# A change to a kernel

A Trainium2 kernel in raw Bass. Each change is traced through the code before it is run; then its result is given, and at the end why.

## The inputs

From the reference program:

~~~python
D_MODEL = 1024
BATCH = 1
SEQ = 1024
DEPTH = 1
DEC_BATCH = 8
DEC_SEQ = 8
PAST_LEN = 512
PAGE_SIZE = 128
DA_HEADS = 4
DA_HD = 64
DA_VD = 2 * DA_HD
DA_WIDTH = DA_HEADS * DA_VD
DA_QK = DA_HEADS * 2 * DA_HD
RW_HEADS = 8
RW_HD = 64
RW_WIDTH = RW_HEADS * RW_HD
RW_W_RANK = 64
RW_A_RANK = 64
RW_G_RANK = 128
RW_PROJ = 3 * RW_WIDTH + RW_W_RANK + RW_A_RANK + RW_G_RANK
RW_GN_EPS = 64e-5
MIX_WIDTH = DA_WIDTH + RW_WIDTH
IN_PROJ = 2 * DA_QK + DA_WIDTH + RW_PROJ
PEER_HEADS = 8
PEER_NKEYS = 128
PEER_EXPERTS = PEER_NKEYS * PEER_NKEYS
PEER_KD = 128
PEER_TOPK = 16
PEER_CHUNK = 128
ROPE_THETA = 10000.0
Q_BLOCK = 128
NORM_EPS = 1e-6
NEG_INF = -1e30
kernel_name = 'hybrid_diffattn_rwkv7_peer_step'
~~~

The reference program's inputs, by name, type and shape:

~~~text
x_prompt: float32 [1, 1024, 1024]
x_sample: float32 [8, 8, 1024]
cache_k: float32 [1, 40, 128, 4, 128]
cache_v: float32 [1, 40, 128, 4, 128]
state_wkv: float32 [1, 8, 8, 64, 64]
state_shift: float32 [1, 8, 1792]
page_table: int32 [8, 4]
attn_norm: float32 [1, 1024]
w_in: float32 [1, 1024, 3328]
w_out: float32 [1, 1024, 1024]
da_lambda_q1: float32 [1, 64]
da_lambda_k1: float32 [1, 64]
da_lambda_q2: float32 [1, 64]
da_lambda_k2: float32 [1, 64]
da_subln: float32 [1, 128]
rw_mu: float32 [1, 1792]
rw_w0: float32 [1, 512]
rw_w_up: float32 [1, 64, 512]
rw_a0: float32 [1, 512]
rw_a_up: float32 [1, 64, 512]
rw_g_up: float32 [1, 128, 512]
rw_k_k: float32 [1, 512]
rw_k_a: float32 [1, 512]
rw_r_k: float32 [1, 8, 64]
rw_ln_w: float32 [1, 512]
rw_ln_b: float32 [1, 512]
ffn_norm: float32 [1, 1024]
peer_wq: float32 [1, 1024, 2048]
peer_sub_keys: float32 [1, 8, 2, 128, 128]
peer_u: float32 [1, 16384, 1024]
peer_v: float32 [1, 16384, 1024]
final_norm: float32 [1024]
~~~

## The kernel

This version passes the check below. Parts that the changes do not touch are left out, as marked.

~~~python
from contextlib import ExitStack
import numpy as np
import concourse.bass as bass
from concourse import mybir
F32 = mybir.dt.float32
U32 = mybir.dt.uint32
I32 = mybir.dt.int32
ALU = mybir.AluOpType
ACT = mybir.ActivationFunctionType
AX_X = mybir.AxisListType.X
P = 128
D = 1024
KD = D // P
SEQ = 1024
PT = SEQ // P
NT = PT + 1
ROWS = NT * P
# ... lines 18 to 48 left out
            carry(self.eng, self.carrier)
class Mem:
    def __init__(self, nc, ctx, tag):
        self.nc, self.ctx, self.tag, self.sems = nc, ctx, tag, []
    def sb(self, name, shape, dt=F32):
        return self.ctx.enter_context(self.nc.sbuf_tensor(f"{self.tag}_{name}", shape, dt))
    def ps(self, name, shape, dt=F32):
        return self.ctx.enter_context(self.nc.psum_tensor(f"{self.tag}_{name}", shape, dt))
    def sem(self, name, from_zero=False):
        sem = self.nc.alloc_semaphore(f"{self.tag}_{name}")
        if not from_zero:
            self.sems.append(sem)
        return sem
    def prime(self):
        engines = (self.nc.sync, self.nc.gpsimd, self.nc.tensor, self.nc.scalar, self.nc.vector)
        for n, s in enumerate(self.sems):
            engines[n % 5].sem_inc(s, ONE)
        self.nc.all_engine_barrier()
def carry(eng, carrier):
    eng.sem_inc(carrier, 1)
def rows(t, n=P):
    return bass.ds(t * P, n)
def in_projection(nc, T):
    return
def attention(nc, T):
    return
def time_mixing(nc, T):
    return
# ... lines 77 to 83 stand in the diff
QUART = D // 4
PER = NJ * PH
W = RW
NPAIR = RH // 2
LEVELS = 6
SLEVELS = 3
KEYS = PAST + ST
IG = 512
NG = (IN + IG - 1) // IG
NQ, NV = 2 * QK // IG, (2 * QK + H * VD) // IG
CW = 2 * QW
NC = PH * QW // CW
MOST = 4
NU = NG * NT
PASSES = ((0,), (1, 2, 3, 4), (5, 6, 7, 8))
UNITS = tuple((t, n) for tiles in PASSES for n in range(NG) for t in tiles)
def turns_after(g):
    t, n = UNITS[g]
    if g < NG - 1:
        return [(g // 2 + 1, g % 2)]
    early = {(1, 0): [(4, 0)], (2, 0): [(4, 1)], (1, NG - 1): [(5, 0)], (2, NG - 1): [(5, 1), (6, 0)],
             (3, NG - 1): [(6, 1)], (5, 0): [(7, 0), (7, 1)], (6, 0): [(8, 0), (8, 1)]}
    return early.get((t, n), [])
def fold_order():
    order = [("T", 0, 0), ("T", 0, 1)]
    for c in range(1, 2 * PH):
        order += [("T", c, 0), ("T", c, 1), ("R", c - 1, 0), ("R", c - 1, 1)]
    return tuple(order + [("R", 2 * PH - 1, 0), ("R", 2 * PH - 1, 1)])
FOLD = fold_order()
def projection_steps():
    steps = [("turn", 0, 0), ("turn", 0, 1)]
    for g in range(NU):
# ... lines 116 to 186 left out
def rows_of(t):
    return P if t < LAST else SROWS
def peer(nc, T):
    slots = [(t, j, h) for t in range(NT) for j in range(NJ if t < LAST else NJ // 2) for h in range(PH)]
# ... lines 191 to 239 left out
        half = FOLD[u][2]
        return half, sum(1 for v_ in FOLD[:u + 1] if v_[2] == half)
    def last_of(load):
        return max(g for g in range(NU) if load_of(g) == load)
# ... lines 244 to 251 left out
    hn_rows = nc.dram_tensor("scratch_hn_rows", (ROWS, D), F32, kind="Internal").ap()
# ... lines 253 to 256 left out
    with ExitStack() as ctx:
        m = Mem(nc, ctx, "pe")
        ident = m.sb("ident", [P, P])
        st = m.sb("st", [P, 24])
# ... lines 261 to 263 left out
        by8 = m.sb("by8", [P, NJ])
# ... lines 265 to 268 left out
        gateT = m.sb("gateT", [P, 2, PH, NJ])
        idx = m.sb("idx", [P, 2, PH * NJ], U32)
        dot = m.sb("dot", [P, NBUF])
        gelu = m.sb("gelu", [P, NBUF])
# ... lines 273 to 300 left out
        cum = m.sb("cum", [P, P])
        cum_x = m.sb("cum_x", [P, P])
        tot = m.sb("tot", [P, SB])
        tri = m.sb("tri", [P, 2, CH])
        lev = m.sb("lev", [P, LEVELS, CH])
        state = m.sb("state", [P, NPAIR, RD])
        Sp = m.sb("Sp", [P, NPAIR, 2, RD])
        ep = m.sb("ep", [P, NPAIR, SB])
        hs = m.sb("hs", [P, 8, RH])
        causal = m.sb("causal", [P, P])
        subln = m.sb("subln", [P, VD])
        lam = m.sb("lam", [P, 4])
        sums = m.sb("sums", [P, 2])
        top2 = m.sb("top2", [P, 2])
        mx = m.sb("mx", [P, 2])
        inv = m.sb("inv", [P, 4])
        hst = m.sb("hst", [P, 4, H])
        with ExitStack() as early:
            e = Mem(nc, early, "ip")
            ip_w = e.sb("w", [P, 2, KD, IG])
            ip_xT = e.sb("xT", [P, MOST, KD, P])
            ip_o = e.sb("o", [P, 2, 3, IG])
            ip_turn = e.sb("turn", [P, 2, 512])
            mu = e.sb("mu", [P, RP])
            e.sb("hold_hnR", [P, 2 * P])
            ip_x = e.sb("x", [P, D])
            ip_rope = e.sb("rope", [P, MOST, 4, 32])
            ip_g = e.sb("g", [P, KD])
# ... lines 329 to 335 stand in the diff
            e = Mem(nc, early, "at")
            kT = e.sb("kT", [P, H, SEQ])
            vs = e.sb("v", [P, PT, H * VD])
        with ExitStack() as early:
            e = Mem(nc, early, "wk")
            keys = e.sb("keys", [P, PH, 2, NK])
            wqT = e.sb("wqT", [P, 2, D])
            e.sb("hold_v", [P, H * VD])
            wkc = e.sb("wkc", [P, 2, KD, NK])
        with ExitStack() as early:
            e = Mem(nc, early, "tm")
            big = e.sb("big", [P, NPAIR, SB, CH])
            sstate = e.sb("sstate", [P, NPAIR, SB, RD])
            seq_of = e.sb("seq_of", [P, SB, CH])
            seq_row = e.sb("seq_row", [P, SB])
        with ExitStack() as early:
            e = Mem(nc, early, "at")
            kp = [e.sb(f"kp{i}", [P, NPAGE, QK]) for i in range(2)]
            vp = [e.sb(f"vp{i}", [P, NPAGE, H * VD]) for i in range(2)]
        m.sb("old_keys", [P, 2 * H * SEQ])
        ip_xs = [ip_x[:], vs[:, PT - 2:PT, :].rearrange("p a b -> p (a b)")]
        with ExitStack() as early:
            e = Mem(nc, early, "tm")
            ps = e.sb("ps", [P, RP])
            with ExitStack() as inner:
                p = Mem(nc, inner, "tm").sb("p", [P, RP])
            with ExitStack() as inner:
                i_ = Mem(nc, inner, "tm")
# ... lines 364 to 369 left out
                R_ = i_.sb("R", [P, W])
# ... lines 371 to 403 left out
        with ExitStack() as early:
            e = Mem(nc, early, "op")
            op_mT = e.sb("mT", [P, KD, P])
            op_h = e.sb("h", [P, D])
            op_gf = e.sb("gf", [P, D])
            op_hn = e.sb("hn", [P, D])
        m.sb("small_part", [P, 4 * D])
# ... lines 411 to 444 left out
        with ExitStack() as early:
            w_out = Mem(nc, early, "op").sb("w", [P, KD, D])
# ... lines 447 to 449 left out
        m.sb("large_part", [P, 8 * D])
# ... lines 451 to 455 left out
        B = m.ps("B", [P, 4, 512])
# ... lines 457 to 460 left out
        tm_const_in = m.sem("tm_const_in")
        set_up = m.sem("set_up")
        dve_chain = m.sem("dve_chain")
        gathered = [m.sem(f"gathered{b}") for b in range(NBUF)]
        f = sems("fg", """hn_in y_in gy_in pick_ready hnR_done hnR_ready gl_ready dotted gelu_done Z_ready v_used out_taken
            y_squared y_summed y_root y_ready y_stored""")
        c = sems("tk", """sc_read best_read below_ready exp_done idxE_ready idx_turned idx_ready gateE_ready gate_turned
            gate_ready""")
        ip = sems("ip", "summed squared scaled turned xT done rotated copied split mu_in shift_in shifted shift_stored zero_in")
        ip_rope_in = [m.sem(f"ip_rope_in{i}") for i in range(MOST)]
        ip_w_in = [m.sem(f"ip_w_in{i}") for i in range(2)]
        ip_x_in = [m.sem(f"ip_x_in{i}") for i in range(2)]
        ip_stored = [m.sem(f"ip_stored{i}") for i in range(2)]
        wk = sems("wk", "keys_in done")
        wk_stored = [m.sem(f"wk_stored{i}") for i in range(2)]
        wk_out = [m.sem(f"wk_out{i}") for i in range(2)]
        s = sems("tm", """act_part dve_part p_in sstate_in lo_turned lora_done cum_done turned copied
            paired masked ml_ready x_done x_copied y_done t_ready sp_ready r_done r_copied sa_done sa_copied yy_done
            st_done state_ready big_ready y_centered y_squared y_sum y_root out_ready state_stored""")
        at = sems("at", """k_in q_in v_in lam_dots lam_exp turned copied scored
            max_ready exp_done A_ready A_turned AT_ready pv_done o_copied o_squared o_sums o_root o_ready
            page_in pidx_ready sconst_in kp_turned kp_copied ATs_done ATs_copied pickw_ready oT_copied""")
        kp_in = [m.sem(f"at_kp_in{i}") for i in range(2)]
        vp_in = [m.sem(f"at_vp_in{i}") for i in range(2)]
        vnew_in = [m.sem(f"at_vnew_in{i}") for i in range(2)]
        w_out_in = [m.sem(f"op_w_out_in{i}") for i in range(2)]
        op = sems("op", """h_in gf_in turned copied summed added h_stored squared root hn_ready
# ... lines 488 to 493 stand in the diff
                    for x in range(4)]
        def stored_of(units, i):
            return sum(48 if n >= NV else 16 for _, n in UNITS[i:units:2])
        def split_of(units):
            return sum(1 for _, n in UNITS[:units] if n >= NV)
        @block.sync
        def _(sp):
            def project_stored(units):
                for i in range(2):
                    sp.wait_ge(ip_stored[i], stored_of(units, i))
            def load_w(i):
                name, n = loads[i]
                cn = cols_of(n) if name == "w_in" else IG
                at_ = n * IG
                sp.dma_start(ip_w[:, i % 2, :, 0:cn], T[name].rearrange("(k p) n -> p k n", p=P)[:, :, at_:at_ + cn]
                             ).then_inc(ip_w_in[i % 2], 16)
            def load_x(t):
                sp.dma_start(ip_xs[t % 2], T["x"][rows(t), :]).then_inc(ip_x_in[t % 2], 16)
            def load_rope(t):
                sp.dma_start(ip_rope[:, t % MOST], T["rope"][rows(t), :, :]).then_inc(ip_rope_in[t % MOST], 16)
            def store_unit(g):
                t, n = UNITS[g]
                cn = cols_of(n)
                if n < NQ:
                    sp.wait_ge(ip["rotated"], rotated_of(g + 1))
                    sp.dma_start(T["q" if n == 0 else "k_all"][rows(t), :], ip_o[:, g % 2, 0, :]
                                 ).then_inc(ip_stored[g % 2], 16)
# ... lines 521 to 523 left out
                sp.dma_start(T["v_all"][rows(t), :] if n < NV else T["p_all"][rows(t), at_],
                             ip_o[:, g % 2, 0, 0:cn]).then_inc(ip_stored[g % 2], 16)
                if n >= NV:
                    sp.wait_ge(ip["split"], split_of(g + 1))
                    sp.dma_start(moved_rows[1 + t * P:1 + (t + 1) * P, at_], ip_o[:, g % 2, 1, 0:cn]
                                 ).then_inc(ip_stored[g % 2], 16)
                    sp.dma_start(kept_rows[rows(t), at_], ip_o[:, g % 2, 2, 0:cn]).then_inc(ip_stored[g % 2], 16)
# ... lines 531 to 579 left out
            def load_p(t):
                project_stored(last_unit(t) + 1)
                R = rows_of(t)
                if t < LAST:
                    sp.dma_start(p[:], kept_rows[rows(t), :]).then_inc(s["p_in"], 16)
# ... lines 585 to 597 left out
            def mix_in_time(t):
                for k in tm_labels(t):
                    if k == 2:
                        if t:
                            sp.wait_ge(op["scores_done"], NC * t)
                        sp.dma_start(at_k[:], T["k_all"][rows(t), :]).then_inc(at["k_in"], 16)
                        sp.dma_start(mix[:, 0:QK], T["q"][rows(t), :]).then_inc(at["q_in"], 16)
                        if t == 1:
                            fold_stored()
                        if t < LAST:
                            sp.dma_start(vs[:, t, :], T["v_all"][rows(t), :]).then_inc(at["v_in"], 16)
# ... lines 609 to 639 left out
                    for b in range(SB):
                        if k - SB_STEPS * b == 11 and b + 2 < SB:
                            sp.wait_ge(at["pv_done"], PT * H + b + 1)
                            load_new(b + 2)
                    yield
                for k in range(5):
                    yield
            def project_out(t):
                R = rows_of(t)
                def load_wk(c_):
                    if t == 0 and c_ == 0:
                        fold_stored()
                    sp.dma_start(wkr[:, c_ % 2].rearrange("p c k n -> p c (k n)"), wk_rows[c_]
                                 ).then_inc(wk_in[c_ % 2], 16)
                for k in range(OP_STEPS):
                    if k == 0:
                        sp.wait_ge(at["o_ready"], t + 1)
                        if t == LAST:
                            load_w_out(0)
                            load_w_out(1)
                        sp.dma_start(op_h[0:R], T["x"][rows(t, R), :]).then_inc(op["h_in"], 16)
                        sp.dma_start(op_gf[:], T["ffn_norm"].partition_broadcast(P)).then_inc(op["gf_in"], 16)
                    if k == 14:
                        sp.wait_ge(op["summed"], 2 * t + 2)
                        load_wk(0)
                        load_wk(1)
                    if k == 15:
# ... lines 667 to 674 stand in the diff
                    if k == 25 and t == 1:
                        sp.wait_ge(ip["summed"], NT)
                        load_hn(0)
# ... lines 678 to 695 stand in the diff
                    sp.dma_start(gy[32 * x:32 * x + 32, :],
                                 T["final_norm"][x * QUART:(x + 1) * QUART].partition_broadcast(32)).then_inc(f["gy_in"], 16)
            def load_y(t):
                n = 4 if t < LAST else 2
                sp.wait_ge(op["h_stored"], 16 * (t + 1))
                for x, src in enumerate(quarters(T["h"], t)):
                    sp.dma_start(y[32 * x:32 * x + 32, 0:n, :], src).then_inc(f["y_in"], 16)
            def store_y(t):
                n = 4 if t < LAST else 2
                sp.wait_ge(f["y_ready"], t + 1)
                for x, dst in enumerate(quarters(T["y_all"], t)):
                    sp.dma_start(dst, y[32 * x:32 * x + 32, 0:n, :]).then_inc(f["y_stored"], 16)
            def slot(n):
                t, k = n // PER, n % PER
                if n == 0:
                    project_stored(NU)
                    load_y(0)
                if t and k == 4:
                    load_gy(t)
                if t and k == 20:
                    store_y(t - 1)
# ... lines 717 to 724 stand in the diff
            sp.wait_ge(s["state_stored"], 32)
        @block.gpsimd
        def _(pool):
            nc.gpsimd.memset(eps[:, 0:1], EPS).then_inc(set_up, 1)
            nc.gpsimd.memset(eps[:, 1:2], GN_EPS).then_inc(set_up, 1)
            nc.gpsimd.memset(Z[:], 0.0).then_inc(set_up, 1)
            nc.gpsimd.memset(Sp[:], 0.0).then_inc(set_up, 1)
            nc.gpsimd.memset(state[:], 0.0).then_inc(set_up, 1)
            nc.gpsimd.memset(wa_0[:], 0.0).then_inc(set_up, 1)
            nc.gpsimd.memset(ones[:], 1.0).then_inc(set_up, 1)
            def constants():
                pool.wait_ge(ip["done"], 1)
                for n, name in enumerate(("da_lambda_q1", "da_lambda_k1", "da_lambda_q2", "da_lambda_k2")):
                    pool.dma_start(lam_in[:, n, :], T[name].partition_broadcast(P)).then_inc(const_in, 16)
                pool.dma_start(causal[:], T["causal"]).then_inc(const_in, 16)
                pool.dma_start(subln[:], T["da_subln"].partition_broadcast(P)).then_inc(const_in, 16)
                pool.dma_start(iota[:], T["iota16"].partition_broadcast(P)).then_inc(const_in, 16)
                pool.dma_start(mu[:], T["rw_mu"].partition_broadcast(P)).then_inc(ip["mu_in"], 16)
                pool.dma_start(p[0:SB, :], T["shift"]).then_inc(ip["shift_in"], 16)
                none = T["x"][ROWS - 2:ROWS, :].rearrange("a b -> (a b)").unsqueeze(0)
                pool.dma_start(moved_rows[0:1, :], none[:, 0:RP]).then_inc(ip["zero_in"], 16)
                pool.dma_start(keys[:], T["sub_keys"]).then_inc(wk["keys_in"], 16)
                pool.dma_start(wa_0[0:1, :], T["rw_w0"].unsqueeze(0)).then_inc(tm_const_in, 16)
                pool.dma_start(wa_0[64:65, :], T["rw_a0"].unsqueeze(0)).then_inc(tm_const_in, 16)
                for n in vec:
                    pool.dma_start(vec[n][:], T["rw_" + n].partition_broadcast(P)).then_inc(tm_const_in, 16)
                pool.dma_start(wa_up[0:64, :], T["rw_w_up"]).then_inc(tm_const_in, 16)
# ... lines 752 to 800 left out
            def slot(n):
                t, j, h = slots[n]
                b = n % NBUF
                if n == 0:
                    for i in range(2):
                        pool.wait_ge(ip_stored[i], stored_of(NU, i))
                if n == begin(t):
                    pool.wait_ge(c["idx_ready"], t + 1)
                if n >= NBUF:
                    pool.wait_ge(f["v_used"], n - NBUF + 1)
                pool.indirect_dma_start(buf[b][:], None, T["experts"], bass.IndirectOffsetOnAxis(
                    ap=idx[:, t % 2, h * NJ + j:h * NJ + j + 1], axis=0)).then_inc(gathered[b], 16)
            run(slot, {"ip": project, "tm": mix_in_time, "at": attend, "op": project_out, "topk": topk})
        @block.tensor
        def _(pe):
# ... lines 816 to 881 left out
            def mix_in_time(t):
                if t == 0:
                    pe.wait_ge(tm_const_in, 16 * TM_CONSTS_IN)
                for t in (t,):
                    R, smp = rows_of(t), int(t == LAST)
# ... lines 887 to 1121 left out
                pe.wait_ge(at["oT_copied"], SB)
                for h in range(H):
                    last = nc.tensor.transpose(B[0:SROWS, 0, h * P:(h + 1) * P], oT[:, h, :], ident[:])
                last.then_inc(at["pv_done"], 1)
                for _ in range(5):
                    yield
            def project_out(t):
                R = rows_of(t)
                for k in range(OP_STEPS):
                    if k == 4:
                        pe.wait_ge(at["o_ready"], t + 1)
                        for n in range(KD):
                            last = nc.tensor.transpose(B[:, n // 4, n % 4 * P:n % 4 * P + R], mix[0:R, n * P:(n + 1) * P],
                                                       ident[0:R, 0:R])
                            if n % 4 == 3:
                                last.then_inc(op["turned"], 1)
                    if 6 <= k < 14:
                        half, n0 = (k - 6) // 4, (k - 6) % 4 * 2
                        if n0 == 0:
                            pe.wait_ge(op["copied"], 2 * t + 2)
                        if half == 0 and n0 in (0, 4):
                            pe.wait_ge(w_out_in[n0 // 4], 16 * (t + 1))
                        for n in (n0, n0 + 1):
                            last = nc.tensor.matmul(B[0:R, 2 + half, :], op_mT[:, n, 0:R], w_out[:, n, half * 512:(half + 1) * 512], start=(n == 0),
                                                    stop=(n == KD - 1))
                        if n0 == 6:
                            last.then_inc(op["summed"], 1)
# ... lines 1149 to 1155 stand in the diff
                    if 19 <= k < 19 + 3 * NC and (k - 19) % 3 < 2:
                        n_, q_ = (k - 19) // 3, (k - 19) % 3
                        if q_ == 0:
                            pe.wait_ge(op["hnT"], 2 * t + 2)
                            pe.wait_ge(wk_in[n_ % 2], 16 * (2 * t + n_ // 2 + 1))
                        for n in range(4 * q_, 4 * q_ + 4):
                            last = nc.tensor.matmul(B[0:R, n_, :], mix[:].rearrange("p (k t) -> p k t", k=KD)[:, n, 0:R],
                                                    wkr[:, n_ % 2, :, n, :], start=(n == 0), stop=(n == KD - 1))
                        if q_ == 1:
                            last.then_inc(op["scores_done"], 1)
                    yield
            def topk(t):
                for k in range(TOPK_STEPS):
                    if k == TOPK_STEPS - 3:
                        pe.wait_ge(c["idxE_ready"], t + 1)
                        if t == 0:
                            pe.wait_ge(ip["xT"], 2 * NT)
                        pe.wait_ge(f["y_root"], max(t - 1, 0))
                        for h in range(PH):
                            last = nc.tensor.matmul(psW[:, h * NJ:(h + 1) * NJ], spread[:, h].rearrange("p i k -> p (i k)"),
                                                    by8[:], start=True, stop=True)
                        last.then_inc(c["idx_turned"], 1)
                    if k == TOPK_STEPS - 2:
                        pe.wait_ge(c["idx_ready"], t + 1)
                        pe.wait_ge(c["gateE_ready"], t + 1)
                        for h in range(PH):
                            last = nc.tensor.matmul(psW[:, PER + h * NJ:PER + (h + 1) * NJ],
                                                    spread[:, h].rearrange("p i k -> p (i k)"), by8[:], start=True, stop=True)
                        last.then_inc(c["gate_turned"], 1)
                    yield
# ... lines 1186 to 1196 stand in the diff
                nc.tensor.matmul(psW[:, 0:4], mod32[:].rearrange("p x r -> p (x r)"), st[:, 4:8],
                                 start=True, stop=True).then_inc(f["y_summed"], 1)
            def v_sum(n):
                t, j, h = slots[n]
                if n == begin(t):
                    pe.wait_ge(f["out_taken"], t)
                pe.wait_ge(f["Z_ready"], n + 1)
                turn = j % 4
                for x in range(4):
                    last = nc.tensor.matmul(psO[32 * x:32 * x + 32, j // 4, :], Z[:, n % NZ, 24 - 8 * turn:56 - 8 * turn],
                                            buf[n % NBUF][:, D + x * QUART:D + (x + 1) * QUART],
                                            start=(turn == 0 and h == 0), stop=False, skip_group_check=True)
                last.then_inc(f["v_used"], 1)
            def slot(n):
                t, j, h = slots[n]
                if n == 0:
                    repeat_hn(0, 0)
                    repeat_hn(0, 1)
                if h in (2, 5) and n - h + PH < TOTAL:
                    repeat_hn(n // PH + 1, (h - 2) // 3)
                if n >= SUM_LAG:
                    v_sum(n - SUM_LAG)
                if t and n == begin(t) + 8:
                    sum_y(t - 1)
            run(slot, {"ip": project, "tm": mix_in_time, "at": attend, "op": project_out, "topk": topk})
            for n in range(TOTAL - SUM_LAG, TOTAL):
                v_sum(n)
            sum_y(LAST)
        @block.scalar
        def _(act):
            act.wait_ge(set_up, 7)
            def project(part):
                for i in range(*part):
                    kind, g, q_ = IP[i - 1] if 1 <= i <= len(IP) else ("end", 0, 0)
                    if kind == "turn" and q_ == 1:
                        act.wait_ge(ip["turned"], 2 * g + 2)
                        nc.scalar.activation(ip_xs[g % 2], ip_xs[g % 2], ACT.Square, accum_out=ip_r[:, 0, g:g + 1]
                                             ).then_inc(ip["summed"], 1)
                        act.wait_ge(ip["summed"], g + 1)
                        nc.scalar.activation(ip_r[:, 1, g:g + 1], ip_r[:, 0, g:g + 1], ACT.Sqrt, bias=eps[:, 0:1],
                                             scale=1.0 / D).then_inc(ip["squared"], 1)
                    if kind == "unit" and q_ == 1 and UNITS[g][1] >= NQ:
                        t, n = UNITS[g]
                        act.wait_ge(ip["done"], g + 1)
                        act.wait_ge(ip_stored[g % 2], stored_of(g, g % 2))
# ... lines 1242 to 1259 left out
            def mix_in_time(t):
                for t in (t,):
                    R, smp = rows_of(t), int(t == LAST)
                    G = 1 if smp else 2
                    NL = SLEVELS if smp else LEVELS
                    for k in tm_labels(t):
# ... lines 1266 to 1274 left out
                        if k == 7:
                            act.wait_ge(s["dve_part"], ND * t + KK_SCALED)
                            nc.scalar.activation(e_in[0:R], kk[0:R], ACT.Square).then_inc(s["act_part"], 1)
# ... lines 1278 to 1322 left out
                        if k == 61:
                            act.wait_ge(s["y_centered"], t + 1)
                            nc.scalar.activation(R_[0:R], yc[0:R], ACT.Square).then_inc(s["y_squared"], 1)
# ... lines 1326 to 1330 left out
            def attend(t):
# ... lines 1332 to 1334 left out
                for t in (t,):
                    n = (t + 1) * P
                    for k in range(AT_STEPS):
                        h, kh = (k - 7) // 8, (k - 7) % 8
                        u = t * H + h
                        if 7 <= k < 39:
                            if kh == 2:
                                for cc in range(2):
                                    act.wait_ge(at["max_ready"], 2 * u + cc + 1)
                                    nc.scalar.activation(prob[:, cc, 0:n], B[:, 2 * cc:2 * cc + 2, :].rearrange(
                                        "p b k -> p (b k)")[:, 0:n], ACT.Exp, bias=mx[:, cc:cc + 1],
                                        accum_out=sums[:, cc:cc + 1]).then_inc(at["exp_done"], 1)
# ... lines 1347 to 1358 left out
            def square(t, R):
                act.wait_ge(at["o_copied"], H * min(t + 1, PT) + (1 if t == LAST else 0))
                nc.scalar.activation(at_sq[t == LAST][0:R], mix[0:R, 0:H * VD], ACT.Square).then_inc(at["o_squared"], 1)
# ... lines 1362 to 1365 left out
            def attend_sample():
                for k in range(SB_LEAD):
                    yield
                for k in range(SB_STEPS * (SB - 1) + SB_LONG):
                    for b in range(SB):
# ... lines 1371 to 1376 left out
                        if kb == 6:
                            act.wait_ge(at["max_ready"], 2 * PT * H + b + 1)
                            act.wait_ge(at["ATs_done"], b)
                            nc.scalar.activation(sprob[:, 0:PAST], B[:, 2, :], ACT.Exp, bias=mx[:, 0:1], accum_out=sums[:, 0:1])
                            nc.scalar.activation(sprob[:, PAST:KEYS], B[:, 3, 0:ST], ACT.Exp, bias=mx[:, 0:1],
                                                 accum_out=sums[:, 1:2]).then_inc(at["exp_done"], 1)
                        if kb == 11:
                            act.wait_ge(at["pv_done"], PT * H + b + 1)
                            nc.scalar.activation(oT[:, :, b * ST:(b + 1) * ST],
                                                 B[:, 0, 0:H * ST].rearrange("p (h t) -> p h t", h=H),
                                                 ACT.Copy).then_inc(at["oT_copied"], 1)
                    yield
                for k in range(5):
                    if k == 0:
                        act.wait_ge(at["pv_done"], PT * H + SB + 1)
                        nc.scalar.activation(mix[0:SROWS, 0:H * VD], B[0:SROWS, 0, :],
                                             ACT.Copy).then_inc(at["o_copied"], 1)
                        square(LAST, SROWS)
                    if k == 2:
                        root(LAST, SROWS)
                    yield
            def project_out(t):
                R = rows_of(t)
                for k in range(OP_STEPS):
                    if k == 5:
                        for half in range(2):
                            act.wait_ge(op["turned"], 2 * t + half + 1)
                            nc.scalar.activation(op_mT[:, 4 * half:4 * half + 4, 0:R],
                                                 B[:, half, :].rearrange("p (k t) -> p k t", k=4)[:, :, 0:R],
# ... lines 1406 to 1412 stand in the diff
                                             scale=1.0 / D).then_inc(op["root"], 1)
                    if k == 18:
                        for half in range(2):
                            act.wait_ge(op["hn_turned"], 2 * t + half + 1)
                            nc.scalar.activation(mix[:].rearrange("p (k t) -> p k t", k=KD)[:, 4 * half:4 * half + 4, 0:R],
                                                 B[:, half, :].rearrange("p (k t) -> p k t", k=4)[:, :, 0:R],
                                                 ACT.Copy).then_inc(op["hnT"], 1)
                    if k >= 21 and k % 3 == 0 and (k - 21) // 3 < NC:
                        n_ = (k - 21) // 3
                        act.wait_ge(op["scores_done"], NC * t + n_ + 1)
                        if t:
                            act.wait_ge(c["sc_read"], PH * (t - 1) + 2 * n_ + 2)
                        nc.scalar.activation(scores[0:R, 2 * n_:2 * n_ + 2, :].rearrange("p h n -> p (h n)"), B[0:R, n_, :],
                                             ACT.Copy).then_inc(op["sc_copied"], 1)
                    yield
            def topk(t):
                for k in range(TOPK_STEPS):
                    if k == TOPK_STEPS - 5:
                        act.wait_ge(c["below_ready"], t + 1)
                        nc.scalar.activation(best[:], best[:], ACT.Exp).then_inc(c["exp_done"], 1)
                    yield
            def make_pick(g_):
                j = slots[g_ * PH][1]
                act.wait_ge(f["hnR_done"], 2 * g_)
                nc.scalar.activation(pick[:], ident[:, 8 * j:8 * j + 8].unsqueeze(2).broadcast_to([P, 8, TOPK]),
                                     ACT.Copy).then_inc(f["pick_ready"], 1)
            def repeat_hn(g_, half):
                act.wait_ge(f["hnR_done"], 2 * g_ + half + 1)
                if g_ >= 2 and half == 0:
                    act.wait_ge(f["dotted"], (g_ - 1) * PH)
                nc.scalar.activation(hnR[:, g_ % 2, half * 512:(half + 1) * 512], psH[:], ACT.Copy).then_inc(f["hnR_ready"], 1)
            def norm_y(t):
                G = 4 if t < LAST else 2
                act.wait_ge(f["out_taken"], t + 1)
                for n in range(4):
                    act.wait_ge(f["y_squared"], 4 * t + n)
                    nc.scalar.activation(junk, y[:, min(n, G - 1), :], ACT.Square, accum_out=st[:, 4 + n:5 + n]
                                         ).then_inc(f["y_squared"], 1)
            def root_y(t):
                act.wait_ge(f["y_summed"], t + 1)
                nc.scalar.activation(st[:, 8:12], psW[:, 0:4], ACT.Sqrt, bias=eps[:, 0:1],
                                     scale=1.0 / D).then_inc(f["y_root"], 1)
            def gate(n):
                col, h = n % NBUF, slots[n][2]
                act.wait_ge(f["dotted"], n + 1)
                nc.scalar.activation(gelu[:, col:col + 1], dot[:, col:col + 1], ACT.Gelu_apprx_tanh).then_inc(f["gelu_done"], 1)
                if h == 0:
                    act.wait_ge(f["gl_ready"], n // PH + 1)
                act.wait_ge(f["gelu_done"], n + 1)
                if n >= NZ:
                    act.wait_ge(f["v_used"], n - NZ + 1)
                nc.scalar.activation(Z[:, n % NZ, 24:32], gl[:, n // PH % 2, h, :], ACT.Copy,
                                     scale=gelu[:, col:col + 1]).then_inc(f["Z_ready"], 1)
            def slot(n):
                t, j, h = slots[n]
                if n == 0:
                    act.wait_ge(const_in, 16 * CONSTS_IN)
                    make_pick(0)
                    repeat_hn(0, 0)
                    repeat_hn(0, 1)
                if n - h + PH < TOTAL:
                    if h == 0:
                        make_pick(n // PH + 1)
                    if h in (4, 7):
                        repeat_hn(n // PH + 1, (h - 4) // 3)
                if n >= ACT_LAG:
                    gate(n - ACT_LAG)
                if t and n == begin(t) + 5:
                    norm_y(t - 1)
                if t and n == begin(t) + 11:
                    root_y(t - 1)
            junk = psW[:, 256:512]
            run(slot, {"ip": project, "tm": mix_in_time, "at": attend, "op": project_out, "topk": topk})
            for n in range(TOTAL - ACT_LAG, TOTAL):
                gate(n)
            norm_y(LAST)
            root_y(LAST)
        @block.vector
        def _(dve):
            dve.wait_ge(set_up, 7)
            dve.wait_ge(first_in, 16 * FIRST_IN)
            chain = Chain(dve, dve_chain)
            def constants():
                dve.wait_ge(const_in, 16 * CONSTS_IN)
                nc.vector.reduce_sum(mod8[:], ident[:].rearrange("p (j i) -> p i j", i=8), axis=AX_X)
                nc.vector.reduce_sum(by8[:], ident[:].rearrange("p (j i) -> p j i", i=8), axis=AX_X)
                for x in range(4):
# ... lines 1500 to 1521 left out
            def rotate(g):
# ... lines 1523 to 1535 left out
                dve.wait_ge(ip_stored[g % 2], stored_of(g, g % 2))
                nc.vector.tensor_tensor(ip_o[:, g % 2, 0, :], ip_turn[:, 0, :], ip_turn[:, 1, :], ALU.add
                                        ).then_inc(ip["rotated"], 1)
            def split(g):
# ... lines 1540 to 1543 left out
                dve.wait_ge(ip_stored[g % 2], stored_of(g, g % 2))
# ... lines 1545 to 1582 left out
            def mix_in_time(t):
                if t == 0:
                    dve.wait_ge(tm_const_in, 16 * TM_CONSTS_IN)
                for t in (t,):
                    R, smp = rows_of(t), int(t == LAST)
# ... lines 1588 to 1845 left out
                            chain(nc.vector.tensor_tensor(inv[:, 2:3], top2[:, 0:1], top2[:, 1:2], ALU.max))
                            nc.vector.tensor_scalar(mx[:, 0:1], inv[:, 2:3], -1.0, None, ALU.mult).then_inc(at["max_ready"], 1)
                        if kb == 7:
                            dve.wait_ge(at["exp_done"], 2 * PT * H + b + 1)
                            chain(nc.vector.tensor_tensor(inv[:, 0:1], sums[:, 0:1], sums[:, 1:2], ALU.add))
                            chain(nc.vector.reciprocal(inv[:, 1:2], inv[:, 0:1]))
                            chain(nc.vector.tensor_tensor(inv[:, 3:4], inv[:, 1:2], coefl[:], ALU.mult))
                            nc.vector.tensor_scalar(pickw[:], pickp[:], inv[:, 3:4], None, ALU.mult).then_inc(at["pickw_ready"], 1)
                        if kb == 9:
                            dve.wait_ge(at["ATs_done"], b + 1)
                            nc.vector.tensor_copy(ATs[:, 0:NPAGE, :], B[:, 3, 128:256].rearrange("p (g t) -> p g t", g=NPAGE))
                            nc.vector.tensor_copy(ATs[0:ST, NPAGE, :], B[0:ST, 3, 256:288]).then_inc(at["ATs_copied"], 1)
                    yield
                for k in range(5):
                    if k == 1:
                        norm_sum(LAST, SROWS)
                    if k == 3:
                        norm(LAST, SROWS)
                    yield
            def project_out(t):
                R = rows_of(t)
                for k in range(OP_STEPS):
                    if k == 14:
                        dve.wait_ge(op["summed"], 2 * t + 2)
                        dve.wait_ge(op["h_in"], 16 * (t + 1))
                        nc.vector.tensor_tensor(op_h[0:R], op_h[0:R], B[0:R, 2:4, :].rearrange("p b n -> p (b n)"),
                                                ALU.add).then_inc(op["added"], 1)
                    if k == 16:
# ... lines 1874 to 1880 stand in the diff
                R = rows_of(t)
                def top_of(h, i, cc):
                    if cc == 0:
                        dve.wait_ge(op["sc_copied"], NC * t + h // 2 + 1)
                    src = scores[:, h, cc * NK:(cc + 1) * NK]
                    if i == 0 and cc == 0 and t + h:
                        dve.wait_ge(c["best_read"], PH // 2 * t + h // 2)
                    chain(nc.vector.max(top[:, cc, i, 0:8], src))
                    chain(nc.vector.max_index(topi[:, cc, i, 0:8], top[:, cc, i, 0:8], src))
                    chain(nc.vector.match_replace(src, top[:, cc, i, 0:8], src, -3e38))
                    chain(nc.vector.max(top[:, cc, i, 8:16], src))
                    last = nc.vector.max_index(topi[:, cc, i, 8:16], top[:, cc, i, 8:16], src)
                    if cc == 1:
                        last.then_inc(c["sc_read"], 1)
                        dve.wait_ge(c["sc_read"], t * PH + h + 1)
                def pairs(h):
                    chain(nc.vector.tensor_copy(topf[:], topi[:]))
                    chain(nc.vector.tensor_tensor(cand[:], top[:, 0].unsqueeze(3).broadcast_to([P, 2, TOPK, TOPK]),
                                                  top[:, 1].unsqueeze(2).broadcast_to([P, 2, TOPK, TOPK]), ALU.add))
                def select(h, i):
                    flat = cand[:, i].rearrange("p a b -> p (a b)")
                    chain(nc.vector.max(best[:, h, 0:8], flat))
                    chain(nc.vector.max_index(besti[:, i, 0:8], best[:, h, 0:8], flat))
                    chain(nc.vector.match_replace(flat, best[:, h, 0:8], flat, -3e38))
                    chain(nc.vector.max(best[:, h, 8:16], flat))
                    chain(nc.vector.max_index(besti[:, i, 8:16], best[:, h, 8:16], flat))
                def places(h):
# ... lines 1908 to 1972 left out
            def norm_y(t):
# ... lines 1974 to 1976 left out
                chain(nc.vector.reciprocal(st[:, 12:16], st[:, 8:12]))
                for i in range(n):
                    last = nc.vector.scalar_tensor_tensor(y[:, i, :], y[:, i, :], st[:, 12 + i:13 + i], gy[:], ALU.mult,
# ... lines 1980 to 1988 left out
            def slot(n):
                t, j, h = slots[n]
                b = n % NBUF
# ... lines 1992 to 1997 left out
                dve.wait_ge(gathered[b], 16 * (n // NBUF + 1))
                nc.vector.tensor_tensor_reduce(buf[b][:, 0:D], buf[b][:, 0:D], hnR[:, n // PH % 2, :], 1.0, 0.0, ALU.mult,
                                               ALU.add, dot[:, n % (NBUF):n % (NBUF) + 1]).then_inc(f["dotted"], 1)
# ... lines 2001 to 2007 left out
def host_arrays(inputs):
    x = np.zeros((ROWS, D), np.float32)
    x[:SEQ] = np.asarray(inputs["x_prompt"]).reshape(SEQ, D)
    x[SEQ:SEQ + SROWS] = np.asarray(inputs["x_sample"]).reshape(SROWS, D)
# ... lines 2012 to 2072 left out
OUTS = {"y_all": (ROWS, D), "k_all": (ROWS, QK), "v_all": (ROWS, H * VD), "p_all": (ROWS, RP),
        "wkv_p": (P, RH // 2, RD), "wkv_s": (P, RH // 2, SB, RD)}
SCRATCH = {"q": (ROWS, QK), "mixed": (ROWS, D), "h": (ROWS, D)}
def kernel(**inputs):
# ... lines 2077 to 2093 left out
    return (y[:SEQ].reshape(1, SEQ, D), y[SEQ:end].reshape(SB, ST, D),
# ... lines 2095 to 2099 left out
~~~

## The check

Each version is built for the chip and then run in the instruction-level simulator with its race detector on. The run must end, and the outputs must be finite and agree with the reference within bounds. A version can fail by a data race, a semaphore race, a deadlock, NaN or inf, wrong values, a read of memory that it has not written, or a refusal by the build. The simulator fills memory that was never written with NaN and refuses most reads of bytes that still belong to an earlier tile.

## Change 1, to the kernel above

~~~diff
--- before.py
+++ after.py
@@ -77,7 +77,8 @@
 def out_projection(nc, T):
     return
 LAST = NT - 1
-NBUF = 8
+NBUF = 7
+BOUNCED = 2
 NZ = 4
 QW = 2 * NK
 NJ = P // 8
@@ -329,7 +330,7 @@
             ip_r = e.sb("r", [P, 3, NT])
         buf = [m.sb(f"buf{b}", [P, 2 * D]) for b in range(NBUF)]
         hnR = m.sb("hnR", [P, 2, D])
-        hn = m.sb("hn", [P, D])
+        hn = m.sb("hn", [P, 3, D])
         y = m.sb("y", [P, 4, QUART])
         mix = m.sb("mix", [P, D])
         with ExitStack() as early:
@@ -488,6 +489,10 @@
             hn_stored hn_turned hnT scores_done sc_copied""")
         wk_in = [m.sem(f"op_wk_in{i}") for i in range(2)]
         block = ctx.enter_context(nc.Block())
+        def hn_of(t):
+            return hn[:, (t + 2) % 3]
+        def op_hn_of(t):
+            return op_hn if t < BOUNCED else hn_of(t)
         def quarters(ap, t):
             n = 4 if t < LAST else 2
             return [ap[bass.ds(t * P, 32 * n), x * QUART:(x + 1) * QUART].rearrange("(g r) c -> r g c", r=32)
@@ -667,8 +672,9 @@
                         sp.wait_ge(op["added"], t + 1)
                         sp.dma_start(T["h"][rows(t, R), :], op_h[0:R]).then_inc(op["h_stored"], 16)
                     if k == 17:
-                        sp.wait_ge(op["hn_ready"], t + 1)
-                        sp.dma_start(hn_rows[rows(t, R), :], op_hn[0:R]).then_inc(op["hn_stored"], 16)
+                        if t < BOUNCED:
+                            sp.wait_ge(op["hn_ready"], t + 1)
+                            sp.dma_start(hn_rows[rows(t, R), :], op_hn[0:R]).then_inc(op["hn_stored"], 16)
                     if k in (21, 24):
                         sp.wait_ge(op["scores_done"], NC * t + (k - 18) // 3)
                         load_wk((k - 21) // 3 + 2)
@@ -678,18 +684,15 @@
                     if k == 25 and t < LAST:
                         sp.wait_ge(op["hn_turned"], 2 * t + 2)
                         sp.wait_ge(op["h_stored"], 16 * (t + 1))
-                        sp.wait_ge(op["hn_stored"], 16 * (t + 1))
+                        sp.wait_ge(op["hn_stored"], 16 * min(t + 1, BOUNCED))
                         load_p(t + 1)
                     yield
             def topk(t):
                 for _ in range(TOPK_STEPS):
                     yield
             def load_hn(t):
-                R = rows_of(t)
                 sp.wait_ge(op["hn_stored"], 16 * (t + 1))
-                if t:
-                    sp.wait_ge(f["hnR_done"], 2 * NJ * t)
-                sp.dma_start(hn[0:R, :], hn_rows[rows(t, R), :]).then_inc(f["hn_in"], 16)
+                sp.dma_start(hn_of(t), hn_rows[rows(t), :]).then_inc(f["hn_in"], 16)
             def load_gy(t):
                 sp.wait_ge(c["gate_turned"], t + 1)
                 for x in range(4):
@@ -717,8 +720,8 @@
                 if t and k == 32:
                     sp.wait_ge(f["y_stored"], 64 * t)
                     load_y(t)
-                if t < LAST and k == 118:
-                    load_hn(t + 1)
+                if n == 1:
+                    load_hn(1)
             run(slot, {"ip": project, "tm": mix_in_time, "at": attend, "op": project_out, "topk": topk})
             store_y(LAST)
             sp.wait_ge(f["y_stored"], 64 * NT)
@@ -1149,7 +1152,7 @@
                     if k == 17:
                         pe.wait_ge(op["hn_ready"], t + 1)
                         for n in range(KD):
-                            last = nc.tensor.transpose(B[:, n // 4, n % 4 * P:n % 4 * P + R], op_hn[0:R, n * P:(n + 1) * P],
+                            last = nc.tensor.transpose(B[:, n // 4, n % 4 * P:n % 4 * P + R], op_hn_of(t)[0:R, n * P:(n + 1) * P],
                                                        ident[0:R, 0:R])
                             if n % 4 == 3:
                                 last.then_inc(op["hn_turned"], 1)
@@ -1186,11 +1189,14 @@
             def repeat_hn(g_, half):
                 t, j, _ = slots[g_ * PH]
                 if half == 0:
-                    pe.wait_ge(f["hn_in"], 16 * (t + 1))
+                    if t < BOUNCED:
+                        pe.wait_ge(f["hn_in"], 16 * (t + 1))
+                    else:
+                        pe.wait_ge(op["hn_ready"], t + 1)
                     pe.wait_ge(f["pick_ready"], g_ + 1)
                 pe.wait_ge(f["hnR_ready"], 2 * g_ + half)
                 nc.tensor.matmul(psH[:], pick[:].rearrange("p i k -> p (i k)"),
-                                 hn[:, half * 512:(half + 1) * 512], start=True, stop=True).then_inc(f["hnR_done"], 1)
+                                 hn_of(t)[:, half * 512:(half + 1) * 512], start=True, stop=True).then_inc(f["hnR_done"], 1)
             def sum_y(t):
                 pe.wait_ge(f["y_squared"], 4 * (t + 1))
                 pe.wait_ge(c["gate_ready"], min(t + 2, NT))
@@ -1406,7 +1412,9 @@
                                                  ACT.Copy).then_inc(op["copied"], 1)
                     if k == 15:
                         act.wait_ge(op["added"], t + 1)
-                        nc.scalar.activation(op_hn[0:R], op_h[0:R], ACT.Square, accum_out=st[0:R, 16:17]
+                        if t >= 3:
+                            act.wait_ge(f["hnR_done"], 2 * NJ * (t - 2))
+                        nc.scalar.activation(op_hn_of(t)[0:R], op_h[0:R], ACT.Square, accum_out=st[0:R, 16:17]
                                              ).then_inc(op["squared"], 1)
                         act.wait_ge(op["squared"], t + 1)
                         nc.scalar.activation(st[0:R, 17:18], st[0:R, 16:17], ACT.Sqrt, bias=eps[0:R, 0:1],
@@ -1874,7 +1882,7 @@
                         dve.wait_ge(op["root"], t + 1)
                         dve.wait_ge(op["gf_in"], 16 * (t + 1))
                         chain(nc.vector.reciprocal(st[0:R, 18:19], st[0:R, 17:18]))
-                        nc.vector.scalar_tensor_tensor(op_hn[0:R], op_h[0:R], st[0:R, 18:19], op_gf[0:R], ALU.mult,
+                        nc.vector.scalar_tensor_tensor(op_hn_of(t)[0:R], op_h[0:R], st[0:R, 18:19], op_gf[0:R], ALU.mult,
                                                        ALU.mult).then_inc(op["hn_ready"], 1)
                     yield
             def topk(t):
~~~

### Trace

1. The hunks, in order.
 - `NBUF` goes 8 to 7 (`buf`, `dot`, `gelu`, `gathered`); `BOUNCED = 2` is new.
 - `hn` grows to `[P, 3, D]`.
 - `hn_of(t)` is slot `(t + 2) % 3`; `op_hn_of(t)` is `op_hn` for tiles 0 and 1, else `hn_of(t)`.
 - SP k 17 stores `hn_rows` for t < 2 only.
 - SP k 25 waits `hn_stored` to at most 32.
 - `load_hn` drops its `hnR_done` wait and loads 128 rows; slot 1 issues `load_hn(1)`, and the k 118 load goes.
 - PE transposes `op_hn_of(t)`; `repeat_hn` reads `hn_of(t)` and waits `hn_in` or `hn_ready`.
 - ACT Square writes `op_hn_of(t)`, with a new `hnR_done` wait for t >= 3.
 - DVE normalises into `op_hn_of(t)`.

2. Space and addresses. One `buf` is 2*1024*4 = 8192 bytes; two more `hn` slots are 8192 bytes. `dot` and `gelu` lose 4 bytes each, so the total does not grow. Offsets in KiB from the start of the `early` block that holds `ip_w`: before, `buf` 0-64, `hnR` 64-72, `hn` 72-76, `y` 76-80, `mix` 80-84. After, `buf` 0-56, `hnR` 56-64, `hn` 64-76, with `y` and `mix` unmoved.

3. What lies below them. `ip_w` is 2*8*512*4 = 32 KiB (0-32), `ip_xT` 16 (32-48), `ip_o` 12 (48-60), `ip_turn` 4 (60-64). `mu` with RP = 1792 is 7 (64-71), `hold_hnR` 1 (71-72), `ip_x` 4 (72-76), and `ip_rope` starts at 76. Thus `hn` slot 2, used by tile 0, stays on `ip_x`; slots 0 and 1 lie on `mu` and the hold. `hnR` moves from `mu` onto `ip_o` and `ip_turn`: `hnR[:, 0]` is 56-60, and `ip_o[:, 1, 1:3]` is also 56-60.

4. New `hn` slots against the projection. `load_hn(0)` into `ip_x` follows `sp.wait_ge(ip["summed"], NT)`, as the bytes require. `load_hn(1)` writes 64-68 at slot 1, after SP's own `project_stored(NU)` at slot 0; the last split has then been stored, so `mu` is finished with. Tile 2 is written at 68-72 by ACT at k 15 after `op["added"]` reaches 3, an increment from the DVE that ran the splits. `run` is left out, so where op(2) stands against the last split is not visible; `BOUNCED = 2` and `load_hn(0)` in op(1) fit op(2) being alongside tile 0's slots, which begin after projection.

5. Slot reuse. Does op(3) overwrite tile 0 too early? Slot (3+2)%3 = 2 is tile 0's; ACT waits `hnR_done` for 2*16*1 = 32, which is tile 0's 16 groups of two. For t = 5 the wait is 96, tiles 0 to 2, and tile 2 is the former holder of slot 1. For t = 8 it is 192, tiles 0 to 5, and tile 5 held slot 1. The DVE write follows ACT through `root`, so it inherits the wait. The transposes of the old holder precede its repeats on PE, and the Trainium skill says matmuls complete in program order there.

6. Reads of new bytes. Tile 8 writes 64 rows; rows 64-127 of slot 1 hold tile 5's finite values, and its `j` reaches only 7, so `pick` uses rows below 64. For t >= 2 PE waits `hn_ready` at t + 1, incremented by the instruction that writes the slot. For tiles 0 and 1 the values are 16 and 32 on `hn_in`, and load 1 is issued at slot 1. SP, however, can issue load 1 while load 0 is unfinished only if `load_y(0)` and its neighbours do not hold it. A question of mixed increments on `hn_in` follows: PE waits 16 while load 1 might add to it. SP's `project_stored(NU)` does not wait on `hn_in`. `load_hn(1)` comes after `sp.wait_ge(op["hn_stored"], 32)`, which says nothing of load 0. Between lie op(1)'s remainder, `load_p(2)` and whatever `run` interleaves; those lines are unseen, so this remains a possible semaphore fault.

7. Deadlock and rings. ACT op(t) waits for tile t-3 to be repeated; with op(t) beside tile t-2's slots or later ones, those repeats are already issued. Pool waits `v_used` at n - 6; the printed gate and sum paths advance one slot at a time. The values of `ACT_LAG` and `SUM_LAG` are left out. `dot` column reuse follows `gathered`, which follows `v_used`, which follows the gate's read.

8. `hnR` against `ip_o`. NG = 7 and NU = 63. The last odd unit is g = 61, tile 7, n = 6; it has n >= NV, so SP issues DMAs reading `ip_o[:, 1, 1]` and `ip_o[:, 1, 2]`, bytes 56-60. Does anything hold ACT's first `hnR[:, 0]` write until those reads end? ACT at slot 0 has `const_in`, `hnR_done`, and no `ip_stored` wait. PE's `repeat_hn(0, 0)` waits `hn_in`, `pick_ready` and `hnR_ready`. `hn_in` comes from `load_hn(0)` in op(1), held by `ip["summed"]` and `hn_stored`, not by unit 61's store.

9. Other routes. Pool and SP do wait for `stored_of(NU, i)` at slot 0; that guarded the old `buf[7]`, whose bytes `hnR` now takes, but those waits do not feed ACT's first repeat. ACT's projection wait for g = 61 covers earlier odd units only, and g = 62 waits on the other parity. `load_p(2)` waits only for tile 2's last unit, in the second pass. Placing the store and `load_hn(0)` on one queue does not by itself show the store done, as the Trainium skill's DMA page states that completion is not FIFO per issuing engine. The former neighbour, `mu`, was read by DVE, whose later increments reach ACT; the DMA reads of unit 61's stores have no such cover on the printed paths.

10. `ip_turn` under `hnR[:, 1]` is written and read by compute engines and lies a group later; no printed line shows a DMA reading it.

11. Weighing. The leading fault is ACT's `hnR[:, 0]` write against unit 61's two stores, unordered on every printed path. A hidden wait in `run` or in the omitted ACT lines could still cover it. The mixed `hn_in` count ranks second. The remaining reuse of `hn` is closed by `hnR_done`. The forecast is a data race, with moderate confidence.

Verdict before the run: it fails with a data race (chance of passing: 42 in 100).

### Result

The version failed with a data race.

~~~text
RaceCondition: Single-core race (core 0)
WRITE(pe_hnR) without proper synchronization with prior op READ(ip_o) that updates pe_ip_stored1 to 1056, but this WRITE only waited on pe_ip_stored1 >= 1024. The prior op is SDMA packets on HWDGE queue of SP (qSPDynamicHW) engines 0,1,2,3,4,5,6,7,8,9,10,11,12,13,14,15 (#224 on engine 0).
Prior Instruction I-517 :  SP DMACopy wait:S[pe_ip_split]>=35 out=[dt.float32@scratch_moved_rows_set+1608960:[[1792, 128], [1, 256]]] in=[dt.float32@ip_o_set+2048:[[3072, 128], [1, 256]]] queue=qSPDynamicHW mode=Copy oob_is_err=True cce_op=AluOpType.bypass single_packet=False ant_dge_precooked=True  update:S[pe_ip_stored1]+=16
Current Instruction I-19459 : ACT Activation wait:S[pe_fg_hnR_done]>=1 out=[dt.float32@pe_hnR_set:[[2048, 128], [1, 512]]] in=[dt.float32@pe_psH_set:[[512, 128], [1, 512]], 0, 1, 0] func=ActivationFunctionType.Copy  update:S[pe_fg_hnR_ready]++1
~~~

## Trying a fix

Steps 8 and 9 found it: I-517 is unit 61's `moved_rows` store, raising `ip_stored1` to 1056; I-19459 is ACT's first `hnR` write, holding only 1024. ACT must wait for 1072 there. Step 6's uncounted `hn_in` order is mended too, by one wait in `load_hn`.

~~~diff
--- before.py
+++ after.py
@@ -693,4 +693,6 @@
             def load_hn(t):
                 sp.wait_ge(op["hn_stored"], 16 * (t + 1))
+                if t:
+                    sp.wait_ge(f["hn_in"], 16 * t)
                 sp.dma_start(hn_of(t), hn_rows[rows(t), :]).then_inc(f["hn_in"], 16)
             def load_gy(t):
@@ -1476,4 +1478,6 @@
                 if n == 0:
                     act.wait_ge(const_in, 16 * CONSTS_IN)
+                    for i in range(2):
+                        act.wait_ge(ip_stored[i], stored_of(NU, i))
                     make_pick(0)
                     repeat_hn(0, 0)
~~~

The full counts on both parities put every projection store before the first `hnR` write, and likewise the earlier uses of `ip_turn`. SP waits for the same totals at slot 0, so the stores should already be issued. Load 1 now follows load 0's increments. No space is added. The remaining risk is the left-out order in `run`: a deadlock, or a hidden race of tile 2's `hn` write against `mu`. Passing is likely. Chance of passing: 77 in 100.

The patched version passed the check.

The run confirms that the wait for 1072 on parity 1 closes the reported race; the patched version was not run on a chip. The patch cures the fault, at the price of overlap between ACT's first slot and the last stores. The parity 0 wait is more order than `hnR` needs, since `ip_o[:, 0]` lies under `buf`. The `hn_in` wait answers a doubt that rests on the left-out `run`.

## Why change 1 failed

The rule is that a compute engine may write a DMA's source bytes again only after it is ordered behind the end of that DMA's reads, as a wait for the full completion count orders it; by the Trainium skill's DMA page a partial count does not show that a DMA is done.

Before the change these bytes belonged to `buf[7]`, whose gathers Pool holds behind `stored_of(NU, i)`, while `hnR` lay on `mu`. On a chip the store could send `hnR` values to `moved_rows`; not run.

The trace in hindsight. The forecast was right. Steps 8 and 9 decided it and hold: the stores of unit 61, the missing `ip_stored` wait on ACT, and the waits of Pool and SP that do not feed ACT. With unit 61's 256 columns the two stores read only 56-57 and 58-59 KiB, within step 8's 56-60.

Step 6's doubt about mixed increments on `hn_in` was not reported by the first run, and the patched version closes it with a wait. Step 4 rested on the unprinted `run` for op(2), and step 7 on the unprinted `ACT_LAG` and `SUM_LAG`; the patched version keeps that code and passes, so these doubts are settled for the check only.

To carry over. When a change moves a buffer onto bytes an earlier phase stores by DMA, recompute the overlap and check that the new buffer's own first writer is ordered behind the full count of the stores that read those bytes, by its own wait or by a chain of waits, since a wait on the old buffer's engine does not carry over by itself.
